# A change to a kernel

A Trainium2 kernel in Tile. Each change is traced through the code before it is run; then its result is given, and at the end why.

## The inputs

From the reference program:

~~~python
D_MODEL = 2048
BATCH = 1
SEQ = 1024
DEPTH = 1
NSA_HEADS = 16
NSA_GROUPS = 4
NSA_HEAD_DIM = 64
NSA_REP = NSA_HEADS // NSA_GROUPS
NSA_WIDTH = NSA_HEADS * NSA_HEAD_DIM
KV_WIDTH = NSA_GROUPS * NSA_HEAD_DIM
CMP_BLOCK = 32
CMP_STRIDE = 16
CMP_HIDDEN = 128
SEL_BLOCK = 64
SEL_TOPK = 8
WINDOW = 512
Q_BLOCK = 128
SSM_WIDTH = 1024
SSM_GROUP = 16
SSM_GROUPS = SSM_WIDTH // SSM_GROUP
SSM_STATE = 64
DT_MIN = 1e-3
DT_MAX = 1e-1
REL_BUCKETS = 32
REL_MAX_DIST = 128
DEEPNORM_ALPHA = (2 * DEPTH) ** 0.25
DEEPNORM_BETA = (8 * DEPTH) ** -0.25
LN_EPS = 1e-5
MASK_VALUE = -1e30
FORCE_VALUE = 1e4
IN_SPLITS = (NSA_WIDTH, 6 * KV_WIDTH, 3 * NSA_HEADS, NSA_WIDTH, SSM_WIDTH, SSM_WIDTH, D_MODEL, D_MODEL)
IN_WIDTH = sum(IN_SPLITS)
kernel_name = 'hybrid_nsa_s5_gated_block'
~~~

The reference program's inputs, by name, type and shape:

~~~text
x: float32 [1, 1024, 2048]
c: float32 [1, 2048]
w_ada: float32 [1, 2048, 6144]
b_ada: float32 [1, 6144]
w_in: float32 [1, 2048, 9776]
rel_bias: float32 [32, 16]
cmp_pos_k: float32 [1, 32, 64]
cmp_pos_v: float32 [1, 32, 64]
w_cmp_k1: float32 [1, 2048, 128]
w_cmp_k2: float32 [1, 128, 64]
w_cmp_v1: float32 [1, 2048, 128]
w_cmp_v2: float32 [1, 128, 64]
ssm_a_re: float32 [1, 64, 64]
ssm_a_im: float32 [1, 64, 64]
ssm_log_dt: float32 [1, 64]
ssm_b_re: float32 [1, 64, 64, 16]
ssm_b_im: float32 [1, 64, 64, 16]
ssm_c_re: float32 [1, 64, 16, 64]
ssm_c_im: float32 [1, 64, 16, 64]
ssm_d: float32 [1, 1024]
w_glu: float32 [1, 1024, 1024]
b_glu: float32 [1, 1024]
w_branch_nsa: float32 [1, 1024, 2048]
w_branch_ssm: float32 [1, 1024, 2048]
w_out: float32 [1, 2048, 2048]
ln_g: float32 [1, 2048]
ln_b: float32 [1, 2048]
~~~

## The kernel

This version passes the check below. Parts that the changes do not touch are left out, as marked.

~~~python
import math
from contextlib import ExitStack
import concourse.bass as bass
from concourse import mybir
F32 = mybir.dt.float32
F32R = mybir.dt.float32r
I32 = mybir.dt.int32
AF = mybir.ActivationFunctionType
ALU = mybir.AluOpType
AX = mybir.AxisListType
PSUM = bass.MemoryType.PSUM
DRAM = bass.MemoryType.DRAM
ADD, SUB, MUL, MAX, MIN = ALU.add, ALU.subtract, ALU.mult, ALU.max, ALU.min
D = 2048
T = 1024
KT = 16
H = 16
G = 4
NB = 8
ALPHA = 2.0 ** 0.25
EPS = 1e-5
NEG = 1e30
# ... lines 23 to 29 stand in the diff
def row_stats(nc, pool, st):
    V, S = nc.vector, nc.scalar
    mv = pool.tile([128, 2], F32, name="mv", tag="mv", bufs=2)
    V.bn_aggr(mv, st)
    v = pool.tile([128, 3], F32, name="rsd", tag="rsd", bufs=2)
    V.tensor_scalar(v[:, 0:1], mv[:, 1:2], EPS, None, op0=ADD)
    V.reciprocal(v[:, 1:2], v[:, 0:1])
    S.activation(v[:, 2:3], v[:, 1:2], AF.Sqrt)
    V.scalar_tensor_tensor(v[:, 1:2], v[:, 2:3], v[:, 2:3], v[:, 0:1], op0=MUL, op1=MUL)
    V.tensor_scalar(v[:, 1:2], v[:, 1:2], -0.5, 1.5, op0=MUL, op1=ADD)
    V.tensor_tensor(mv[:, 1:2], v[:, 2:3], v[:, 1:2], op=MUL)
    return mv
def _hybrid(es, tc, A, out):
    nc = tc.nc
    V, S, P, PE = nc.vector, nc.scalar, nc.gpsimd, nc.tensor
    ld, st_ = nc.sync.dma_start, nc.sync.dma_start
    rd = nc.sync.dma_start
    def f(ap):
        return ap.bitcast(F32)
    dp = es.enter_context(tc.tile_pool(name="dram", bufs=1, space=DRAM))
    def scratch(name, shape):
        return dp.tile(shape, F32, name=name)
    us_d = [scratch(f"us_d{i}", [8, 16, 8, 128]) for i in range(8)]
    y_d = [scratch(f"y_d{i}", [8, 16, 8, 128]) for i in range(8)]
    y2_d = [scratch(f"y2_d{i}", [128, T]) for i in range(8)]
    cin_d = [scratch(f"cin_d{i}", [128, 16, 64]) for i in range(4)]
    q_d = [scratch(f"q_d{i}", [64, 8, T]) for i in range(G)]
    k_d = [[scratch(f"k_d{w}_{g}", [2, 64, T]) for g in range(G)] for w in range(2)]
    v_d = [[[scratch(f"v_d{w}_{g}_{hf}", [128, 4, 128]) for hf in range(2)] for g in range(G)] for w in range(2)]
    za_d = [scratch(f"za_d{i}", [128, T]) for i in range(8)]
    zb_d = [scratch(f"zb_d{i}", [128, T]) for i in range(8)]
    ga_d = [scratch(f"ga_d{i}", [128, T]) for i in range(16)]
    gb_d = [scratch(f"gb_d{i}", [128, T]) for i in range(16)]
    gate_d = scratch("gate_d", [1, D])
    na_d = [scratch(f"na_d{i}", [128, 512]) for i in range(16)]
    m_d = [scratch(f"m_d{i}", [128, 512]) for i in range(16)]
    kcc_d = scratch("kcc_d", [128, G, 64])
    vcc_d = scratch("vcc_d", [64, G, 128])
    tz_d = [scratch(f"tz_d{g}", [4, 128, 384]) for g in range(G)]
    bf_d = scratch("bf_d", [128, 512])
# ... lines 70 to 75 stand in the diff
    ones = cst.tile([128, 128], F32, name="ones")
    V.memset(ones, 1.0)
    bada = cst.tile([128, KT, 2], F32, name="bada")
    ld(bada, A["bada"])
# ... lines 80 to 131 stand in the diff
            for i in range(2):
                V.bn_stats(st6[:, 2 * c + i], t[c][:, 512 * i:512 * i + 512])
        mv = row_stats(nc, p0, st6)
        for c in range(2):
            if c == 0:
                V.tensor_scalar(t[c], t[c], mv[:, 0:1], mv[:, 1:2], op0=SUB, op1=MUL)
            else:
                nm = p0.tile([128, 1], F32, name="nm", tag="nm", bufs=2)
# ... lines 140 to 288 stand in the diff
        ld(oh, A["onehot"][:, 384:])
# ... lines 290 to 303 stand in the diff
            for hf in range(2):
                cs = slice(512 * c + 256 * hf, 512 * c + 256 * hf + 256)
                o = gp[:, 256 * hf:256 * hf + 256]
                for u in range(4):
                    wg = stp.tile([128, 4, 256], F32, name="wg", tag="stg")
                    ld(wg, A["w_gate"][4 * u:4 * u + 4, :, cs].rearrange("k p c -> p k c"))
                    for i in range(4):
                        r = 32 * i
                        PE.matmul(o[r:r + 32], cP[:, 4 * u + i], wg[:, i], start=u == 0, stop=u == 3, tile_position=(0, r))
                    yield
            cs = slice(512 * c, 512 * c + 512)
            s = stage()
            t, b = s[:, :512], s[0:32, 512:]
            S.copy(t, gp)
            S.copy(b, gp[0:32])
            ld(b, A["b_gate"][0:1, cs].to_broadcast([32, 512]))
            g2 = bank()
            PE.matmul(g2[0:32], ones[:, 0:32], t, start=True, stop=True)
# ... lines 322 to 328 stand in the diff
    for n, w in (("ks", 0), ("kw", 1)):
        for i in range(2):
            jobs.append((TILES[n][i], ev_k, w, i))
# ... lines 332 to 387 stand in the diff
    def split(pool, src):
        hi = pool.tile([128, 512], F32R, name="op", tag="op")
        S.copy(hi, src)
        lo = pool.tile([128, 512], F32R, name="op", tag="op")
        V.tensor_tensor(lo, src, f(hi), op=SUB)
        return hi, lo
    def product(w, *sums, rp=None):
        for u in range(2):
            with tc.high_priority(offset=WPRI):
                hi, lo = w_unit(w[:, 4 * u:4 * u + 4], rp=rp)
            for ps, x in sums:
                for j in range(4):
                    k = 4 * u + j
                    PE.matmul(ps, hi[:, j], x[k][0], start=k == 0, stop=False)
                    PE.matmul(ps, hi[:, j], x[k][1], start=False, stop=False)
                    PE.matmul(ps, lo[:, j], x[k][0], start=False, stop=k == 7)
    def fetch(*srcs):
        t, c = stage(), 0
        for x in srcs:
            w = x.shape[-1]
            rd(t[:, c:c + w], x)
            c += w
        return t
    def operand(pool, srcs):
        x = []
        for hi_, lo_ in srcs:
            p = [pool.tile([128, 512], F32R, name="op", tag="op") for _ in range(2)]
            rd(f(p[0]), hi_)
            rd(f(p[1]), lo_)
            x.append(p)
        return x
    halves = [slice(0, 512), slice(512, 1024)]
    def glu(psum, pools, gp):
        x = [[], []]
        for k in range(8):
            t = fetch(y2_d[k])
            for hf in range(2):
                x[hf].append(split(pools[hf], t[:, halves[hf]]))
        for i in range(8):
            ps = [psum(), psum()]
            product(A["w_glu"][i], (ps[0], x[0]), (ps[1], x[1]))
            y2, zb = fetch(y2_d[i]), fetch(zb_d[i])
            for hf in range(2):
                t = gp.tile([128, 512], F32, name="t", tag="gt", bufs=2)
                S.activation(t, ps[hf], AF.Tanh, bias=hb[:, i:i + 1], scale=0.5)
                V.scalar_tensor_tensor(t, t, 1.0, y2[:, halves[hf]], op0=ADD, op1=MUL)
                V.tensor_tensor(t, t, zb[:, halves[hf]], op=MUL)
                hi = gp.tile([128, 512], F32R, name="hi", tag="ghi", bufs=2)
                lo = gp.tile([128, 512], F32R, name="lo", tag="glo", bufs=2)
# ... lines 437 to 455 left out
    def branch_nsa(psum, pool, hf, rp=None):
# ... lines 457 to 466 left out
    def merged(mp, srcs, load=False):
        m = []
        for t in srcs:
            hi = mp.tile([128, 512], F32R, name="m", tag="m")
            lo = mp.tile([128, 512], F32R, name="m", tag="m")
            if load:
                raw = mp.tile([128, 512], F32, name="mraw", tag="mraw", bufs=MR)
# ... lines 474 to 479 left out
    with (tc.tile_pool(name="at2", bufs=1, side="right") as ap,
          tc.tile_pool(name="opx", bufs=16, side="right") as opx, tc.tile_pool(name="aps2", bufs=1, space=PSUM) as aps):
        att = Attention(env, ap, aps, min(qb for _, qb in late), NB, dict(pw=PWB, psl=4, pt=3, s=PS_, t=PT, o=1, q=2, pc=2, k=2))
        def work():
# ... lines 484 to 488 left out
        w, n, grp = work(), 0, None
        for u, (g, qb) in enumerate(late):
            if g != grp:
                att.group(g)
                grp = g
# ... lines 494 to 496 left out
        for _ in w:
            pass
    mp = es.enter_context(tc.tile_pool(name="mp", bufs=32, side="right"))
    tl = es.enter_context(tc.tile_pool(name="tl", bufs=1, side="right"))
# ... lines 501 to 503 left out
    def out_tokens(m, hf, final, ahead=None):
        r = [tl.tile([128, D], F32, name="r", tag="r", bufs=5) for _ in range(4)]
        stt = [tl.tile([128, 4, 6], F32, name="stt", tag="stt", bufs=5) for _ in range(4)]
        def norm(b, last=False):
# ... lines 508 to 516 left out
        def times(a, mk, b, hi, lo, k):
# ... lines 518 to 520 left out
            PE.matmul(a, mk[1][:, t], hi, start=False, stop=k == KT - 1)
        kept = {}
        for c in range(4):
            cs = slice(512 * c, 512 * c + 512)
# ... lines 525 to 527 left out
            for bs in ((0, 1), (2, 3)) if split_up else (range(4),):
                acc = [psum_a() if c % 2 and b > 1 else psum_e() for b in bs]
                for k in range(KT):
                    if k in kept:
                        hi, lo = kept[k]
                    elif split_up and k >= 8:
                        raw = tl.tile([128, 512], F32, name="wraw", tag="wraw", bufs=3)
                        ld(raw, A["w_out"][k][:, cs])
                        hi, lo = kept[k] = split(opd, raw)
                    else:
                        with tc.high_priority(offset=WPRI):
                            hi, lo = w_unit(A["w_out"][k][:, cs], [128, 512], tl)
                    if split_up and k >= 8:
                        continue
                    for b, a in zip(bs, acc):
                        times(a, m[k], b, hi, lo, k)
                for b, a in zip(bs, acc):
                    for k in kept:
                        times(a, m[k], b, *kept[k], k)
                for b, a in zip(bs, acc):
                    x = fetch(A["x"][512 * hf + 128 * b:512 * hf + 128 * b + 128, cs])[:, :512]
                    V.tensor_tensor(r[b][:, cs], a, rows["gate"][:, cs], op=MUL)
# ... lines 550 to 555 left out
            for b in range(4):
                norm(b)
    n_ps = [0]
    def psum_ae():
        n_ps[0] += 1
        return psum_a() if n_ps[0] <= 2 else psum_e()
    m = [merged(mp, branch_nsa(psum_ae, opd, 1, tl))]
    rows = {n: tl.tile([128, D], F32, name=n) for n in ("ln_g", "ln_b", "gate")}
    for c in range(4):
        cs = slice(512 * c, 512 * c + 512)
        for n, t in rows.items():
# ... lines 567 to 573 stand in the diff
        return ap.bitcast(F32)
    def split(name, src, shape, bufs=1):
        hi = cp.tile(shape, F32R, name=name + "h", tag=name + "h", bufs=bufs)
        lo = cp.tile(shape, F32R, name=name + "l", tag=name + "l", bufs=bufs)
        S.copy(hi, src)
        V.tensor_tensor(lo, src, f(hi), op=SUB)
        return hi, lo
    for kind in range(2):
        n = "kv"[kind]
        raw = cp.tile([128, 8, G, 68], F32, name="craw", tag="craw")
        V.memset(raw[:, :, :, 64:68], 0.0)
        pos = cp.tile([128, 8, 2], F32, name="cpos", tag="cpos")
        ld(pos, A["pos_" + n])
        V.tensor_copy(raw[:, :, 0, 64:66], pos)
        for par in range(2):
            for g in range(G):
                rd(raw[64 * par:64 * par + 64, :, g, 0:64], cin_d[2 * kind + g // 2][64 * (g % 2):64 * (g % 2) + 64, par::2])
        t = split("ct", raw, [128, 8, G, 68])
        hid = bank()
# ... lines 593 to 599 stand in the diff
                o = hid[:, :264]
                PE.matmul(o, wh[:, j], a[0], start=i == 0, stop=False)
                PE.matmul(o, wh[:, j], a[1], start=False, stop=False)
                PE.matmul(o, wl[:, j], a[0], start=False, stop=i == 15)
        b = cp.tile([128, 1], F32, name="cb", tag="cb")
        S.copy(b, hid[:, 64:65])
        u_ = cp.tile([128, 256], F32, name="cu", tag="cu")
        V.tensor_scalar(u_.rearrange("p (g n) -> p g n", g=G), hid[:, :264].rearrange("p (g n) -> p g n", g=G)[:, :, 0:64],
                        b, None, op0=ADD)
        z = cp.tile([128, 256], F32, name="cz", tag="cz")
        V.tensor_tensor(z, u_, u_, op=MUL)
        V.tensor_scalar(z, z, 0.044715, 1.0, op0=MUL, op1=ADD)
        V.tensor_tensor(z, z, u_, op=MUL)
        S.activation(z, z, AF.Tanh, scale=math.sqrt(2 / math.pi))
        V.tensor_scalar(u_, u_, 0.5, None, op0=MUL)
        hd = cp.tile([128, G, 64], F32, name="chd", tag="chd")
        V.memset(hd, 0.0)
        V.scalar_tensor_tensor(hd[:, :, 0:NC], z.rearrange("p (g n) -> p g n", g=G)[:, :, 0:NC], 1.0,
                               u_.rearrange("p (g n) -> p g n", g=G)[:, :, 0:NC], op0=ADD, op1=MUL)
        if kind == 0:
            w2 = cp.tile([128, 128], F32, name="cw2", tag="cw2")
            ld(w2, A["w_k2"])
            w2h, w2l = split("cw2", w2, [128, 128])
            hh, hl = split("chs", hd, [128, G, 64])
            o = bank()
            ov = o[:, :256]
            hh, hl = (x.rearrange("p g n -> p (g n)") for x in (hh, hl))
            PE.matmul(ov, w2h, hh, start=True, stop=False)
            PE.matmul(ov, w2h, hl, start=False, stop=False)
            PE.matmul(ov, w2l, hh, start=False, stop=True)
            for i, x in enumerate(split("cko", ov, [128, 256])):
                rows = slice(64 * i, 64 * i + 64)
                st_(kcc_d[rows], f(x)[rows].rearrange("p (g n) -> p g n", g=G))
        else:
            w2 = cp.tile([128, 64], F32, name="cw2v", tag="cw2v")
            ld(w2, A["w_v2"])
            o = bank()
            for g in range(G):
                PE.matmul(o[0:64, 64 * g:64 * g + 64], hd[:, g], w2, start=True, stop=True)
            vo = cp.tile([64, G, 128], F32R, name="cvo")
            ov = o[0:64, :256].rearrange("p (g d) -> p g d", g=G)
            S.copy(vo[:, :, 0:64], ov)
            V.tensor_tensor(vo[:, :, 64:128], ov, f(vo[:, :, 0:64]), op=SUB)
            st_(vcc_d, f(vo))
class Attention:
    def __init__(self, env, pool, pspool, first, end, bufs):
        self.__dict__.update(env)
        self.pool, self.pspool, self.end, self.bufs = pool, pspool, end, bufs
        self.NK = 128 * end
        self.first = first
# ... lines 650 to 658 left out
    def tl(self, name, shape, dt=F32, kind=None, n=1):
        return self.pool.tile(shape, dt, name=name, tag=name, bufs=self.bufs.get(kind, n) if kind else n)
    def psum(self, tag):
        return self.pspool.tile([128, 512], F32, name="p" + tag, tag="p" + tag, bufs=self.bufs[tag])
    def group(self, g):
        V, rd, NK = self.nc.vector, self.rd, self.NK
        self.g = g
        def f(ap):
            return ap.bitcast(F32)
        if self.first == 0:
            self.window_keys(0, NK)
        self.KS = self.tl("ks", [128, NK], F32R, "k")
        rd(f(self.KS), self.k_d[0][g].rearrange("i d t -> (i d) t")[:, :NK])
        self.BN = self.tl("bn", [128, 4, 256], F32, "kv")
        t = self.tz_d[g]
        rd(self.BN, bass.AP(tensor=t.tensor, offset=t.offset + 127, ap=[[383, 128], [384 * 128, 4], [1, 256]]))
        self.VC = self.tl("vc", [64, 128], F32R, "kv")
        rd(f(self.VC), self.vcc_d[:, g])
        if self.BF is None:
            self.BF = self.tl("bf", [128, 384])
            t = self.bf_d
            rd(self.BF, bass.AP(tensor=t.tensor, offset=t.offset + 127, ap=[[511, 128], [1, 384]]))
        nb = NK // 128
        self.VS = self.tl("vs", [128, nb, 128], F32R, "kv")
        self.VW = self.tl("vw", [128, nb, 128], F32R, "kv")
        for v, t in ((self.VW, self.v_d[1][g]), (self.VS, self.v_d[0][g])):
            for hf in range(2):
                c = slice(4 * hf, min(4 * hf + 4, nb))
                rd(f(v)[:, c], t[hf][:, :c.stop - c.start])
        self.BC = self.tl("bc", [128, 4, 120 - 8 * self.first], F32, "kv")
        V.memset(self.BC[:, :, 0:48], 0.0)
        V.memset(self.BC[:, :, 63:], NEG)
        V.tensor_copy(self.BC[:, :, 48:63], self.BN[:, :, 31:256:16])
# ... lines 692 to 696 left out
    def scores(self, q, h, K, c0, total, cut):
        PE = self.nc.tensor
# ... lines 699 to 706 left out
    def unit(self, qb):
        nc, g = self.nc, self.g
        V, S, PE, P = nc.vector, nc.scalar, nc.tensor, nc.gpsimd
        rd, st_ = self.rd, self.st
        def f(ap):
            return ap.bitcast(F32)
# ... lines 713 to 715 left out
        za = self.tl("za", [128, 2, 128], F32, "q")
# ... lines 717 to 807 left out
        def flip(srcs, n):
            tp = self.psum("t")
# ... lines 810 to 833 left out
        def weigh(pr, blocks, rest=0):
            while len(blocks) > rest:
                bl = blocks[:2]
                del blocks[:2]
                hl = flip([t[h][:, 128 * i:128 * i + 128] for t, i, _ in bl for h in (2 * pr, 2 * pr + 1)], 128)
# ... lines 839 to 891 left out
        V.scalar_tensor_tensor(t, t, 0.5, za, op0=MUL, op1=MUL)
        hl = self.tl("ptl", [128, 512], F32R, "pt").rearrange("p (i r t) -> p i r t", i=2, r=2)
        hi, lo = hl[:, 0], hl[:, 1]
        S.copy(hi, t)
        V.tensor_tensor(lo, t, f(hi), op=SUB)
# ... lines 897 to 906 left out
TILES = _tiles()
class Ssm:
    def __init__(self, nc, tc, A, sc, ident, ld, rd, st_):
        self.nc, self.tc, self.A, self.sc = nc, tc, A, sc
        self.ident, self.ld, self.rd, self.st_ = ident, ld, rd, st_
    def tables(self, tp):
        nc, sc, A, ld = self.nc, self.sc, self.A, self.ld
        V, S = nc.vector, nc.scalar
        n_ = [0]
        turn = [False]
        def t():
            n_[0] += 1
            if turn[0]:
                return tp.tile([128, 32], F32, name="sst", tag="sst", bufs=20)
            return tp.tile([128, 32], F32, name=f"ss{n_[0]}")
# ... lines 922 to 925 left out
        def ts(a, s1, op0, s2=None, op1=None, o=None):
# ... lines 927 to 960 left out
        _, dt = exp(ldt)
# ... lines 962 to 981 left out
        ts(nr, 1.0, ADD, o=PW[0][:, :, 1])
        tt(mag, sn, MUL, PW[1][:, :, 1])
        lam = [[PW[i][:, :, j] for i in range(2)] for j in range(9)]
        turn[0] = True
        for j in range(2, 9):
            cmul(lam[j], lam[j // 2], lam[j - j // 2])
        turn[0] = False
# ... lines 989 to 994 left out
        rd = t()
# ... lines 996 to 1005 left out
        turn[0] = True
# ... lines 1007 to 1022 left out
    def block(self, sp, bank, b, us_d, y_d, y2_d, stage):
        nc, A, ld, rd, st_, ident = self.nc, self.A, self.ld, self.rd, self.st_, self.ident
        V, S, PE = nc.vector, nc.scalar, nc.tensor
        al = slice(4 * b, 4 * b + 4)
        def tl(tag, shape):
            return sp.tile(shape, F32, name=tag, tag=tag)
# ... lines 1029 to 1037 left out
        t1, t2 = tl("t1", [128, 4, 8, 16]), tl("t2", [128, 4, 8, 16])
        x1, x2 = tl("x1", [128, 4, 16]), tl("x2", [128, 4, 16])
# ... lines 1040 to 1050 left out
        def last(a):
# ... lines 1052 to 1055 left out
        tt(t1, mid(bb[0]), RV[0], MUL)
        tt(t2, mid(bb[1]), RV[1], MUL)
        tt(E[0], t1, t2, SUB)
        tt(t1, mid(bb[0]), RV[1], MUL)
        tt(t2, mid(bb[1]), RV[0], MUL)
        tt(E[1], t1, t2, ADD)
        W = [tl(f"v{i}", full) for i in range(2)]
        tt(t1, mid(C[0]), PW[0], MUL)
        tt(t2, mid(C[1]), PW[1], MUL)
        lo, hi = slice(0, 64), slice(64, 128)
        for h, rows in enumerate((lo, hi)):
            tt(W[h][lo], t1[rows], t2[rows], SUB)
        tt(t1, mid(C[0]), PW[1], MUL)
        tt(t2, mid(C[1]), PW[0], MUL)
        for h, rows in enumerate((lo, hi)):
            V.scalar_tensor_tensor(W[h][hi], t1[rows], -1.0, t2[rows], op0=MUL, op1=SUB)
# ... lines 1072 to 1076 left out
        kp = bank()
        ET = [tl(f"et{i}", [128, 4, 128]) for i in range(2)]
        for i in range(2):
            tp = bank()
            for a in range(4):
                PE.transpose(tp[:, 128 * a:128 * a + 128], E[i][:, a].rearrange("p s c -> p (s c)"), ident[:, :128])
            S.copy(ET[i], tp.rearrange("p (a x) -> p a x", a=4))
# ... lines 1084 to 1088 left out
        S.copy(ka[:, :112], kp[:, :112])
        V.scalar_tensor_tensor(ka[:, 112:128], self.dm, self.d[:, b:b + 1], kp[:, 112:128], op0=MUL, op1=ADD)
        Tz = tl("w4", [128, 8, 8, 16])
        for hf in range(2):
            wp = bank()
            for j in range(4):
                off = 16 * (7 - (4 * hf + j))
                PE.transpose(wp[:, 128 * j:128 * j + 128], ka[:, off:off + 128], ident[:, :128])
            S.copy(Tz[:, :, 4 * hf:4 * hf + 4], wp.rearrange("p (t g c) -> p g t c", t=4, g=8))
        X = [bank(), bank()]
        for i in range(2):
            for a in range(4):
# ... lines 1101 to 1107 stand in the diff
        for j in range(7):
            n = 1 << j
            u = [self.UP[i][:, al, j:j + 1].to_broadcast([128, 4, n]) for i in range(2)]
            a, c = slice(0, n), slice(n, 2 * n)
            tt(tv[0][:, :, a], R[0][:, :, a], u[0], MUL)
            tt(tv[1][:, :, a], R[1][:, :, a], u[1], MUL)
            tt(R[0][:, :, c], tv[0][:, :, a], tv[1][:, :, a], SUB)
            tt(tv[0][:, :, a], R[0][:, :, a], u[1], MUL)
            tt(tv[1][:, :, a], R[1][:, :, a], u[0], MUL)
            tt(R[1][:, :, c], tv[0][:, :, a], tv[1][:, :, a], ADD)
        Xv = [x.rearrange("p (a m) -> p a m", a=4) for x in X]
        Gt = [tl(f"e{i}", [128, 4, 128]) for i in range(2)]
        tt(tv[0], Xv[0], R[0], MUL)
        tt(tv[1], Xv[1], R[1], MUL)
        tt(Gt[0], tv[0], tv[1], ADD)
        tt(tv[0], Xv[1], R[0], MUL)
        tt(tv[1], Xv[0], R[1], MUL)
        tt(Gt[1], tv[0], tv[1], SUB)
        Sc = [tl(f"et{i}", [128, 4, 128]) for i in range(2)]
        for i in range(2):
            for a in range(4):
                V.tensor_tensor_scan(Sc[i][:, a], self.rho[:, 4 * b + a:4 * b + a + 1].to_broadcast([128, 128]),
                                     Gt[i][:, a], 0.0, MUL, ADD)
        Hs = [tl(f"e{i}", [128, 4, 128]) for i in range(2)]
        tt(tv[0], Sc[0], R[0], MUL)
        tt(tv[1], Sc[1], R[1], MUL)
        for h, rows in enumerate((lo, hi)):
            tt(Hs[h][lo], tv[0][rows], tv[1][rows], SUB)
        tt(tv[0], Sc[1], R[0], MUL)
        tt(tv[1], Sc[0], R[1], MUL)
        for h, rows in enumerate((lo, hi)):
            tt(Hs[h][hi], tv[0][rows], tv[1][rows], ADD)
        ysb = None
        Y = [bank(), bank()]
# ... lines 1142 to 1148 left out
        for h in range(2):
            S.copy(yp[:, :, h], Y[h].rearrange("p (a m) -> p a m", a=4))
        st_(y_d.rearrange("t c g m -> (t c) (g m)"), ysb.rearrange("p g m -> p (g m)"))
        y = tl("gy", [128, T])
# ... lines 1153 to 1155 left out
        V.tensor_scalar(z, z, 0.044715, 1.0, op0=MUL, op1=ADD)
        tt(z, z, y, MUL)
        S.activation(z, z, AF.Tanh, scale=math.sqrt(2 / math.pi))
# ... lines 1159 to 1163 left out
def _layout(inputs):
# ... lines 1165 to 1170 left out
    wa = i["w_ada"][0]
# ... lines 1172 to 1178 left out
    us = w[:, ng + 48 + 1024:ng + 48 + 2048][:, perm]
# ... lines 1180 to 1212 left out
    oh = np.zeros((32, 768), np.float32)
# ... lines 1214 to 1221 left out
    for qb in range(4, 8):
# ... lines 1223 to 1234 left out
def kernel(**inputs):
# ... lines 1236 to 1240 left out
    aps = {k[3:]: nc.dram_tensor(k, v.shape, mybir.dt.from_np(v.dtype), kind="ExternalInput").ap()
# ... lines 1242 to 1247 left out
~~~

## The check

Each version is built for the chip and then run in the instruction-level simulator with its race detector on. The run must end, and the outputs must be finite and agree with the reference within bounds. A version can fail by a data race, a semaphore race, a deadlock, NaN or inf, wrong values, a read of memory that it has not written, or a refusal by the build. The simulator fills memory that was never written with NaN and refuses most reads of bytes that still belong to an earlier tile. Tile gives a tile its slot at its first write; tiles of one tag take their slots in the order in which the code first writes them, while other ready work may be reordered; a deadlock over slots is found when the kernel is built.

## Change 1, to the kernel above

~~~diff
--- before.py
+++ after.py
@@ -23,7 +23,7 @@
 WPRI = 300
 PS_, PT, PWB, WR = 3, 2, 4, 2
 MR = 2
-EARLY = (6, 6, 6, 4)
+EARLY = (5, 5, 5, 5)
 def hybrid_kernel(tc, A, out):
     with ExitStack() as es:
         _hybrid(es, tc, A, out)
@@ -70,6 +70,9 @@
     ob_d = [[scratch(f"ob_d{hf}_{i}", [2, 128, 512]) for i in range(8)] for hf in range(2)]
     oa_d = [[scratch(f"oa_d{hf}_{g}", [2, 128, 2, 512]) for g in range(G)] for hf in range(2)]
     mb_d = [scratch(f"mb_d{i}", [128, 512]) for i in range(16)]
+    hc_d = [[scratch(f"hc_d{i}_{j}", [7, 128, 2, 512]) for j in range(4)] for i in range(2)]
+    pt_d = [scratch(f"pt_d{i}", [128, T]) for i in range(76)]
+    png_d = scratch("png_d", [128, T])
     cst = es.enter_context(tc.tile_pool(name="cst", bufs=1))
     ident = cst.tile([128, 128], F32, name="ident")
     ld(ident, A["ident"])
@@ -80,52 +83,158 @@
     mods = cst.tile([128, KT, 2], F32, name="mods")
     gts = cst.tile([128, NB, 48], F32, name="gts")
     wp = es.enter_context(tc.tile_pool(name="wp", bufs=3))
-    stp = es.enter_context(tc.tile_pool(name="st", bufs=3))
-    p1 = ExitStack()
-    xh = p1.enter_context(tc.tile_pool(name="xh", bufs=32, side="right"))
+    stp = es.enter_context(tc.tile_pool(name="st", bufs=4))
+    psa = es.enter_context(tc.tile_pool(name="psa", bufs=2, space=PSUM))
+    rawp = []
     def w_unit(src, shape=[128, 4, 128], rp=None):
-        raw = (rp or wp).tile([128, 512], F32, name="wraw", tag="wraw", bufs=3 if rp else WR)
+        raw = (rp or rawp[0]).tile([128, 512], F32, name="wraw", tag="wraw", bufs=3 if rp else WR)
         if len(shape) == 3:
             raw = raw.rearrange("p (k c) -> p k c", k=4)
         ld(raw, src)
+        return w_split(raw, shape)
+    def w_split(raw, shape=[128, 4, 128]):
         hi = wp.tile(shape, F32R, name="whi", tag="whi")
         S.copy(hi, raw)
         lo = wp.tile(shape, F32R, name="wlo", tag="wlo")
         V.tensor_tensor(lo, raw, f(hi), op=SUB)
         return hi, lo
-    hhi, hlo = [None] * KT, [None] * KT
-    w_in = A["w_in"]
-    def mm6(ps, k, hi, lo, ku):
-        a = k == 0
-        z = k == KT - 1
-        for hf in range(2):
-            c = slice(512 * hf, 512 * hf + 512)
-            PE.matmul(ps[hf], hi[:, ku], hhi[k][:, c], start=a, stop=False)
-            PE.matmul(ps[hf], hi[:, ku], hlo[k][:, c], start=False, stop=False)
-        for hf in range(2):
-            c = slice(512 * hf, 512 * hf + 512)
-            PE.matmul(ps[hf], lo[:, ku], hhi[k][:, c], start=False, stop=z)
     def stage(dt=F32):
         return stp.tile([128, T], dt, name="stg", tag="stg")
-    sc_cm = tc.tile_pool(name="sc", bufs=1)
-    sc = sc_cm.__enter__()
-    cP = sc.tile([128, KT, 32], F32, name="cP")
+    p1 = ExitStack()
+    hcp = p1.enter_context(tc.tile_pool(name="hc", bufs=28, side="right"))
+    psb = p1.enter_context(tc.tile_pool(name="psb", bufs=2, space=PSUM))
+    wk = p1.enter_context(tc.tile_pool(name="wk", bufs=3, side="right"))
+    w_in = A["w_in"]
+    turn = [0]
+    def psum_a():
+        return psa.tile([128, 512], F32, name="pa", tag="d")
+    def dbank():
+        turn[0] ^= 1
+        return (psa if turn[0] else psb).tile([128, 512], F32, name="dps", tag="d")
+    def acc():
+        return wk.tile([128, 512], F32, name="acc", tag="acc", bufs=2)
+    lh, rh = slice(0, 512), slice(512, 1024)
+    hc = {}
+    B11, B21, B22, T4, T1, T2, T3 = range(7)
+    PRODUCTS = ((B11, "a", True), (T2, "b", True), (T1, "e", True), (T3, "b", False),
+                (B22, "e", False), (B21, "a", False), (T4, "b", False))
+    def combine(x0, x1, put, to=None):
+        b11, b12, b21, b22 = x0[:, lh], x0[:, rh], x1[:, lh], x1[:, rh]
+        t1, t2 = acc(), acc()
+        P.tensor_tensor(t1, b12, b11, op=SUB)
+        P.tensor_tensor(t2, b22, t1, op=SUB)
+        P.tensor_tensor(b12, b22, b12, op=SUB)
+        for i, x in ((B11, b11), (T2, t2), (T1, t1), (T3, b12), (B22, b22), (B21, b21), (T4, t2)):
+            if i == T4:
+                P.tensor_tensor(t2, b21, t2, op=SUB)
+            d = put(i)
+            S.copy(d[:, 0], x)
+            V.tensor_tensor(d[:, 1], x, f(d[:, 0]), op=SUB)
+            if to is not None:
+                st_(to[i], f(d))
+    def keep(j):
+        def put(i):
+            d = hcp.tile([128, 2, 512], F32R, name="hc", tag="hc")
+            hc[i, j] = d
+            return d
+        return put
+    def fetch_h(half):
+        for i, _, _ in PRODUCTS:
+            for j in range(4):
+                d = hc[i, j] = hcp.tile([128, 2, 512], F32R, name="hc", tag="hc")
+                rd(f(d), hc_d[half][j][i])
+    def weights(wis, half):
+        c = []
+        for wi in wis:
+            t = wk.tile([128, 8, 128], F32, name="wr", tag="wr")
+            ld(t, w_in[wi][:, 8 * half:8 * half + 8])
+            c.append(t)
+        a11, a12, a21, a22 = c[0][:, 0::2], c[0][:, 1::2], c[1][:, 0::2], c[1][:, 1::2]
+        s3 = wk.tile([128, 4, 128], F32, name="ws", tag="ws", bufs=1)
+        P.tensor_tensor(s3, a11, a21, op=SUB)
+        yield w_split(a11)
+        P.tensor_tensor(a11, a22, s3, op=SUB)
+        yield w_split(a11)
+        P.tensor_tensor(a21, a21, a22, op=ADD)
+        yield w_split(a21)
+        yield w_split(s3)
+        P.tensor_tensor(a11, a12, a11, op=SUB)
+        yield w_split(a11)
+        yield w_split(a12)
+        yield w_split(a22)
+    def product(ps, i, hi, lo, first):
+        for j in range(4):
+            bh, bl = hc[i, j][:, 0], hc[i, j][:, 1]
+            PE.matmul(ps, hi[:, j], bh, start=first and j == 0, stop=False, skip_group_check=True)
+            PE.matmul(ps, hi[:, j], bl, start=False, stop=False, skip_group_check=True)
+            PE.matmul(ps, lo[:, j], bh, start=False, stop=j == 3, skip_group_check=True)
+    def dense(pair, half, last):
+        wis = [p[0] for p in pair]
+        w = weights(wis, half)
+        y = [stage(), stage()]
+        if last:
+            for t, wi in zip(y, wis):
+                rd(t, pt_d[wi])
+        c11, c12, c21, c22 = y[0][:, lh], y[0][:, rh], y[1][:, lh], y[1][:, rh]
+        ps = {}
+        s1 = acc() if last else c21
+        for n, (i, b, first) in enumerate(PRODUCTS):
+            with tc.high_priority(offset=WPRI):
+                hi, lo = next(w)
+            if first:
+                ps[b] = dbank()
+            product(ps[b], i, hi, lo, first)
+            if n == 1:
+                S.copy(s1, ps["a"])
+                if last:
+                    u2 = acc()
+                    V.tensor_tensor(u2, ps["b"], s1, op=ADD)
+                    P.tensor_tensor(c12, c12, u2, op=ADD)
+                else:
+                    V.tensor_tensor(c12, ps["b"], s1, op=ADD)
+            elif n == 2:
+                if last:
+                    V.tensor_tensor(c22, ps["e"], c22, op=ADD)
+                else:
+                    S.copy(c22, ps["e"])
+            elif n == 3:
+                u3 = acc()
+                V.tensor_tensor(u3, ps["b"], s1, op=ADD)
+                P.tensor_tensor(c22, c22, u3, op=ADD)
+                if last:
+                    P.tensor_tensor(c21, c21, s1, op=ADD)
+            elif n == 4:
+                V.tensor_tensor(c12, ps["e"], c12, op=ADD)
+            elif n == 5:
+                if last:
+                    V.tensor_tensor(c11, ps["a"], c11, op=ADD)
+                else:
+                    S.copy(c11, ps["a"])
+            elif n == 6:
+                V.tensor_tensor(c21, ps["b"], c21, op=ADD)
+        for t, (wi, ev, *args) in zip(y, pair):
+            if last:
+                ev(t, *args)
+            else:
+                st_(pt_d[wi], t)
+    cp_cm = tc.tile_pool(name="cpl", bufs=1, side="right")
+    cpl = cp_cm.__enter__()
+    cP = cpl.tile([128, KT, 32], F32, name="cP")
     ld(cP, A["c"])
-    ssm = Ssm(nc, tc, A, sc, ident, ld, rd, st_)
-    sct_cm = tc.tile_pool(name="sct", bufs=1)
-    sct = sct_cm.__enter__()
+    xk_cm = tc.tile_pool(name="xk", bufs=10, side="right")
+    xk = xk_cm.__enter__()
     s0 = ExitStack()
     p0 = s0.enter_context(tc.tile_pool(name="p0", bufs=1))
-    pp = s0.enter_context(tc.tile_pool(name="pp0", bufs=1, space=PSUM))
-    NS = 3
-    units = []
-    def load_wa(n):
-        wa = (stp if n % 7 % 2 else p0).tile([128, 2, 512], F32, name="wa", tag="stg" if n % 7 % 2 else "wa", bufs=3 if n % 7 % 2 else 4)
-        ld(wa, A["w_ss"][n // 8][:, 2 * (n % 8):2 * (n % 8) + 2])
+    pp = s0.enter_context(tc.tile_pool(name="pp0", bufs=2, space=PSUM))
+    n_wa = [0]
+    def load_wa(j, n):
+        n_wa[0] += 1
+        wa = stp.tile([128, 2, 512], F32, name="wa", tag="stg")
+        ld(wa, A["w_ss"][j][:, 2 * n:2 * n + 2])
         return wa
     xn, was = [], {}
     for b in range(NB):
-        t = xh.tile([128, T], F32, name=f"xa{b}", tag="xh"), xh.tile([128, T], F32, name=f"xb{b}", tag="xh")
+        t = [hcp.tile([128, T], F32, name="xn", tag="hc") for _ in range(2)]
         st6 = p0.tile([128, 4, 6], F32, name="st6", tag="st6", bufs=2)
         for c in range(2):
             ld(t[c], A["x"][128 * b:128 * b + 128, T * c:T * c + T])
@@ -140,149 +249,117 @@
                 V.tensor_scalar(nm, mv[:, 0:1], mv[:, 1:2], -1.0, op0=MUL, op1=MUL)
                 S.activation(t[c], t[c], AF.Identity, bias=nm, scale=mv[:, 1:2])
         xn.append(t)
-        if b > 1:
-            was[b - 2] = load_wa(b - 2)
-    xs = [(p0 if k == KT - 1 else xh).tile([128, T], F32, name=f"x{k}", tag="x15" if k == KT - 1 else "xh")
-          for k in range(KT)]
+        if b > 3:
+            was[b - 4] = load_wa(0, b - 4)
+    xs = [(hcp if k < 6 else xk).tile([128, T], F32, name="x", tag="hc" if k < 6 else "xk") for k in range(KT)]
     for hf in range(2):
         for k in range(KT):
-            tp = pp.tile([128, 512], F32, name="tp", tag="st", bufs=6)
+            tp = pp.tile([128, 512], F32, name="tp", tag="tp")
             for b in range(4):
                 PE.transpose(tp[:, 128 * b:128 * b + 128], xn[4 * hf + b][k // 8][:, 128 * (k % 8):128 * (k % 8) + 128], ident[:, :128])
             S.copy(xs[k][:, 512 * hf:512 * hf + 512], tp)
-    for k in range(0, KT, 2):
-        mp = pp.tile([128, 512], F32, name="mp", tag="mp", bufs=2)
+    def modulate(j):
+        mp = pp.tile([128, 512], F32, name="mp", tag="mp")
         for n in range(8):
-            wa = was.pop(4 * k + n) if 4 * k + n in was else load_wa(4 * k + n)
+            wa = was.pop(8 * j + n) if 8 * j + n in was else load_wa(j, n)
             for i in range(2):
                 r = 32 * (2 * n % 4 + i)
                 PE.matmul(mp[r:r + 32], cP[:, 2 * n + i], wa[:, i], start=n < 2, stop=n > 5, tile_position=(0, r))
-        pm = p0.tile([128, 512], F32, name="pm", tag="pm", bufs=1)
+        pm = acc()
         S.copy(pm, mp)
+        k = 2 * j
         for i in range(4):
             PE.matmul(mp[:, i:i + 1], pm[:, 128 * i:128 * i + 128], ones[:, :1], start=True, stop=True)
         V.tensor_tensor(mods[:, k:k + 2], mp[:, :4].rearrange("p (k i) -> p k i", k=2), bada[:, k:k + 2], op=ADD)
         V.tensor_scalar(mods[:, k:k + 2, 0:1], mods[:, k:k + 2, 0:1], 1.0, None, op0=ADD)
-        if k % 4 == 0:
-            units.append([w_unit(w_in[TILES["us"][i]][:, k:k + 4]) for i in range(NS)])
-    acc = [[pp.tile([128, 512], F32, name="acc", tag="st", bufs=6) for _ in range(2)] for _ in range(NS)]
-    for k in range(KT):
-        V.tensor_scalar(xs[k], xs[k], mods[:, k, 0:1], mods[:, k, 1:2], op0=MUL, op1=ADD)
-        hhi[k] = xh.tile([128, T], F32R, name=f"hhi{k}", tag="xh")
-        S.copy(hhi[k], xs[k])
-        hlo[k] = xh.tile([128, T], F32R, name=f"hlo{k}", tag="xh")
-        V.tensor_tensor(hlo[k], xs[k], f(hhi[k]), op=SUB)
-        for i in range(NS):
-            mm6(acc[i], k, *units[k // 4][i], k % 4)
-    ssm.tables(sct)
-    def ev_us(ps, i):
-        s = stage()
-        sv_ = s.rearrange("p (s m) -> p s m", s=8)
-        for hf in range(2):
-            S.copy(sv_[:, :, 64 * hf:64 * hf + 64], ps[hf].rearrange("p (m s) -> p s m", s=8))
-        st_(us_d[i].rearrange("s c g m -> (c g) s m"), sv_)
-    for i in range(NS):
-        ev_us(acc[i], i)
-    s0.close()
-    sct_cm.__exit__(None, None, None)
-    psa = es.enter_context(tc.tile_pool(name="psa", bufs=2, space=PSUM))
-    psb = p1.enter_context(tc.tile_pool(name="psb", bufs=2, space=PSUM))
-    turn = [0]
-    def psum_a():
-        return psa.tile([128, 512], F32, name="pa", tag="d")
-    def pair():
-        turn[0] ^= 1
-        return [(psa if turn[0] else psb).tile([128, 512], F32, name="dps", tag="d") for _ in range(2)]
-    pss_cm = tc.tile_pool(name="pss", bufs=4, space=PSUM)
-    pss = pss_cm.__enter__()
-    side = iter(())
-    def dense(wi, ev, *a):
-        ps = pair()
-        for u in range(4):
-            with tc.high_priority(offset=WPRI):
-                hi, lo = w_unit(w_in[wi][:, 4 * u:4 * u + 4])
-            for ku in range(4):
-                mm6(ps, 4 * u + ku, hi, lo, ku)
-            next(side, None)
-        ev(ps, *a)
+        for k in (2 * j, 2 * j + 1):
+            V.tensor_scalar(xs[k], xs[k], mods[:, k, 0:1], mods[:, k, 1:2], op0=MUL, op1=ADD)
+    for j in range(4):
+        modulate(j)
+        combine(xs[2 * j], xs[2 * j + 1], keep(j))
     def bank():
         return pss.tile([128, 512], F32, name="sps", tag="s")
-    def ev_cin(ps, i):
+    def ev_us(y, i):
+        s = stage()
+        S.copy(s.rearrange("p (s m) -> p s m", s=8), y.rearrange("p (m s) -> p s m", s=8))
+        st_(us_d[i].rearrange("s c g m -> (c g) s m"), s.rearrange("p (s m) -> p s m", s=8))
+    def ev_cin(y, i):
         s = stage()
         v = s.rearrange("p (b m) -> p b m", b=16)
-        for hf in range(2):
-            S.copy(v[:, :, 32 * hf:32 * hf + 32], ps[hf].rearrange("p (m b) -> p b m", b=16))
+        S.copy(v, y.rearrange("p (m b) -> p b m", b=16))
         st_(cin_d[i], v)
-    def ev_split(ps, scale):
-        hi, lo = stage(F32R), stage(F32R)
-        for hf in range(2):
-            c = slice(512 * hf, 512 * hf + 512)
-            S.mul(hi[:, c], ps[hf], scale)
-            V.scalar_tensor_tensor(lo[:, c], ps[hf], scale, f(hi[:, c]), op0=MUL, op1=SUB)
-        return f(hi), f(lo)
-    def ev_q(ps, i):
-        hi, lo = ev_split(ps, -0.125)
+    def ev_split(y, scale):
+        hi = stage(F32R)
+        S.mul(hi, y, scale)
+        lo = y.bitcast(F32R)
+        V.scalar_tensor_tensor(lo, y, scale, f(hi), op0=MUL, op1=SUB)
+        return f(hi), y
+    def ev_q(y, i):
+        hi, lo = ev_split(y, -0.125)
         for j in range(2):
             h = 2 * i + j
             st_(q_d[h // 4][:, h % 4], hi[64 * j:64 * j + 64])
             st_(q_d[h // 4][:, 4 + h % 4], lo[64 * j:64 * j + 64])
-    def ev_k(ps, w, i):
-        hi, lo = ev_split(ps, 1.0)
+    def ev_k(y, w, i):
+        hi, lo = ev_split(y, 1.0)
         for j in range(2):
             st_(k_d[w][2 * i + j][0], hi[64 * j:64 * j + 64])
             st_(k_d[w][2 * i + j][1], lo[64 * j:64 * j + 64])
-    def ev_v(ps, w, i):
-        s = stage()
-        for hf in range(2):
-            S.copy(s[:, 512 * hf:512 * hf + 512], ps[hf])
+    def ev_v(y, w, i):
         for hf in range(2):
             tp = bank()
             for b in range(4):
-                PE.transpose(tp[:, 128 * b:128 * b + 128], s[:, 512 * hf + 128 * b:512 * hf + 128 * b + 128], ident[:, :128])
+                PE.transpose(tp[:, 128 * b:128 * b + 128], y[:, 512 * hf + 128 * b:512 * hf + 128 * b + 128], ident[:, :128])
             vt = stp.tile([128, 2, 4, 128], F32R, name="vt", tag="stg")
             tv = tp.rearrange("p (b g d) -> p g b d", b=4, g=2)
             S.copy(vt[:, :, :, 0:64], tv)
             V.tensor_tensor(vt[:, :, :, 64:128], tv, f(vt[:, :, :, 0:64]), op=SUB)
             for j in range(2):
                 st_(v_d[w][2 * i + j][hf], f(vt[:, j]))
-    def ev_silu2(ps, dst):
+    def ev_silu2(y, dst):
         s = stage()
-        for hf in range(2):
-            c = slice(512 * hf, 512 * hf + 512)
-            S.activation(s[:, c], ps[hf], AF.Tanh, scale=0.5)
-            V.scalar_tensor_tensor(s[:, c], s[:, c], 1.0, ps[hf], op0=ADD, op1=MUL)
-        st_(dst, s)
-    def ev_tanh(ps, dst):
+        S.activation(s, y, AF.Tanh, scale=0.5)
+        V.scalar_tensor_tensor(y, s, 1.0, y, op0=ADD, op1=MUL)
+        st_(dst, y)
+    def ev_tanh(y, dst):
+        S.activation(y, y, AF.Tanh, scale=0.5)
+        st_(dst, y)
+    def dense_ng(half, last):
+        raw = wk.tile([128, 8, 64], F32, name="wng", tag="wr")
+        ld(raw, A["w_ng"][:, 8 * half:8 * half + 8])
+        hl = []
+        for i in range(2):
+            t = wp.tile([128, 4, 128], F32R, name="whl", tag="whi")
+            S.copy(t[:, :, 0:64], raw[:, i::2])
+            V.tensor_tensor(t[:, :, 64:128], raw[:, i::2], f(t[:, :, 0:64]), op=SUB)
+            hl.append(t)
         s = stage()
-        for hf in range(2):
-            S.activation(s[:, 512 * hf:512 * hf + 512], ps[hf], AF.Tanh, scale=0.5)
-        st_(dst, s)
-    def dense_ng():
-        ps = pair()
-        for u in range(4):
-            raw = wp.tile([128, 4, 64], F32, name="wng", tag="wraw", bufs=WR)
-            ld(raw, A["w_ng"][:, 4 * u:4 * u + 4])
-            hl = wp.tile([128, 4, 128], F32R, name="whl", tag="whi")
-            S.copy(hl[:, :, 0:64], raw)
-            V.tensor_tensor(hl[:, :, 64:128], raw, f(hl[:, :, 0:64]), op=SUB)
-            for ku in range(4):
-                k = 4 * u + ku
-                for hf in range(2):
-                    c = slice(512 * hf, 512 * hf + 512)
-                    PE.matmul(ps[hf], hl[:, ku], hhi[k][:, c], start=k == 0, stop=False)
-                    PE.matmul(ps[hf], hl[:, ku], hlo[k][:, c], start=False, stop=k == KT - 1)
-        s = stage()
+        if last:
+            rd(s, png_d)
+        for c, ops in ((lh, ((0, B11), (1, B21))), (rh, ((0, B11), (0, T1), (1, B22)))):
+            ps = dbank()
+            n = 0
+            for i, x in ops:
+                for j in range(4):
+                    for part in range(2):
+                        n += 1
+                        PE.matmul(ps, hl[i][:, j], hc[x, j][:, part], start=n == 1, stop=n == 8 * len(ops))
+            if last:
+                V.tensor_tensor(s[:, c], ps, s[:, c], op=ADD)
+            else:
+                S.copy(s[:, c], ps)
+        if not last:
+            st_(png_d, s)
+            return
         low = stp.tile([64, T], F32, name="low", tag="stg")
-        for hf in range(2):
-            c = slice(512 * hf, 512 * hf + 512)
-            S.copy(low[:, c], ps[hf][64:128])
-            V.tensor_tensor(s[0:64, c], ps[hf][0:64], low[:, c], op=ADD)
+        S.copy(low, s[64:128])
+        V.tensor_tensor(s[0:64], s[0:64], low, op=ADD)
         tp = bank()
         for b in range(NB):
             PE.transpose(tp[:, 64 * b:64 * b + 64], s[0:64, 128 * b:128 * b + 128], ident[0:64, 0:64])
         S.activation(gts, tp.rearrange("p (b c) -> p b c", b=NB)[:, :, 0:48], AF.Tanh, scale=0.5)
         V.tensor_scalar(gts, gts, 0.5, 0.5, op0=MUL, op1=ADD)
-    with tc.tile_pool(name="t5", bufs=1) as t5:
+    def t5_steps(t5):
         rb = t5.tile([32, H], F32, name="rb")
         ld(rb, A["rel_bias"])
         oh = t5.tile([32, 384], F32, name="oh")
@@ -290,14 +367,16 @@
         mk = t5.tile([128, 768], F32, name="mk")
         ld(mk, A["dist_mask"][0:1, :].to_broadcast([128, 768]))
         st_(bf_d, mk[:, :512])
-        rbx = t5.tile([32, H, 128], F32, name="rbx")
-        V.tensor_copy(rbx, rb.unsqueeze(2).to_broadcast([32, H, 128]))
         for h in range(H):
+            rbx = t5.tile([32, 128], F32, name="rbx", tag="rbx", bufs=2)
+            V.tensor_copy(rbx, rb[:, h:h + 1].to_broadcast([32, 128]))
             tp = bank()
-            PE.matmul(tp[:, :384], rbx[:, h], oh, start=True, stop=True)
+            PE.matmul(tp[:, :384], rbx, oh, start=True, stop=True)
             ln = t5.tile([128, 384], F32, name="ln", tag="ln", bufs=2)
             V.tensor_tensor(ln, tp[:, :384], mk[:, 384:], op=ADD)
             st_(tz_d[h // 4][h % 4], ln)
+            if h % 4 == 3:
+                yield
     def gate_steps():
         for c in range(4):
             gp = bank()
@@ -322,7 +401,7 @@
             V.tensor_tensor(b, b, g2[0:32], op=ADD)
             st_(gate_d[:, cs], b[0:1])
     jobs = []
-    for i in range(NS, 8):
+    for i in range(8):
         jobs.append((TILES["us"][i], ev_us, i))
     for n, i in (("kc", 0), ("kc", 1), ("vc", 2), ("vc", 3)):
         jobs.append((TILES[n][i % 2], ev_cin, i))
@@ -332,56 +411,96 @@
     for n, w in (("vs", 0), ("vw", 1)):
         for i in range(2):
             jobs.append((TILES[n][i], ev_v, w, i))
-    n_group = []
-    for i in range(0, 8, 2):
-        for j in (i, i + 1):
-            jobs.append((TILES["q"][j], ev_q, j))
-        for j in (i, i + 1):
-            jobs.append((TILES["za"][j], ev_silu2, za_d[j]))
-        n_group.append(len(jobs))
+    for i in range(8):
+        jobs.append((TILES["q"][i], ev_q, i))
+    for i in range(8):
+        jobs.append((TILES["za"][i], ev_silu2, za_d[i]))
+    n_one = len(jobs) // 2
     for i in range(16):
         jobs.append((TILES["ga"][i], ev_tanh, ga_d[i]))
     for i in range(16):
         jobs.append((TILES["gb"][i], ev_tanh, gb_d[i]))
     for i in range(8):
         jobs.append((TILES["zb"][i], ev_silu2, zb_d[i]))
+    pairs = [jobs[i:i + 2] for i in range(0, len(jobs), 2)]
+    one, two = pairs[:n_one], pairs[n_one:]
+    for n in range(4):
+        dense(one[n], 0, False)
+        modulate(4 + n)
+    s0.close()
+    pss_cm = tc.tile_pool(name="pss", bufs=4, space=PSUM)
+    pss = pss_cm.__enter__()
+    def passing(i):
+        return stage(F32R).rearrange("p (i t) -> p i t", i=2)
+    gate = gate_steps()
+    for n in range(4, n_one):
+        dense(one[n], 0, False)
+        j = n - 4
+        if j < 4:
+            combine(xs[8 + 2 * j], xs[9 + 2 * j], passing, hc_d[1][j])
+        elif j < 8:
+            for i in range(7):
+                st_(hc_d[0][j - 4][i], f(hc[i, j - 4]))
+        if j == 3:
+            xk_cm.__exit__(None, None, None)
+        if j >= 4:
+            for _ in range(3):
+                next(gate, None)
+    dense_ng(0, False)
+    with tc.tile_pool(name="t5", bufs=1) as t5:
+        for _ in t5_steps(t5):
+            pass
+    with tc.high_priority(offset=WPRI):
+        fetch_h(1)
+    sc_cm = tc.tile_pool(name="sc", bufs=1)
+    sc = sc_cm.__enter__()
+    ssm = Ssm(nc, tc, A, sc, ident, ld, rd, st_)
+    with tc.tile_pool(name="sct", bufs=1) as sct:
+        ssm.tables(sct)
     sp_cm = tc.tile_pool(name="sp", bufs=1)
     sp = sp_cm.__enter__()
-    side = gate_steps()
-    n = 0
-    for b in range(8):
-        for _ in range(3 if b == 0 else 2):
-            dense(*jobs[n])
-            n += 1
-        ssm.block(sp, bank, b, us_d[b], y_d[b], y2_d[b], stage)
-    for _ in side:
+    for n in range(n_one):
+        dense(one[n], 1, True)
+        if n % 2:
+            b = n // 2
+            if b < 8:
+                ssm.block(sp, bank, b, us_d[b], y_d[b], y2_d[b], stage)
+        next(gate, None)
+    for _ in gate:
         pass
+    cp_cm.__exit__(None, None, None)
+    dense_ng(1, True)
     sp_cm.__exit__(None, None, None)
     sc_cm.__exit__(None, None, None)
-    while n < n_group[0]:
-        dense(*jobs[n])
-        n += 1
     with tc.tile_pool(name="cp", bufs=1) as cp:
-        compress(nc, cp, A, bank, cin_d, kcc_d, vcc_d, ld, rd, st_)
-    dense_ng()
+        compress(nc, cp, A, bank, cin_d, kcc_d, vcc_d, ld, rd, st_, w_split)
     pss_cm.__exit__(None, None, None)
     env = dict(nc=nc, A=A, ld=ld, rd=rd, st=st_, ident=ident, gts=gts, k_d=k_d, v_d=v_d, kcc_d=kcc_d,
                vcc_d=vcc_d, q_d=q_d, za_d=za_d, tz_d=tz_d, bf_d=bf_d, oa_d=oa_d)
     late = [(g, qb) for g in range(G) for qb in range(EARLY[g], NB)]
     with tc.tile_pool(name="at", bufs=1) as ap, tc.tile_pool(name="aps", bufs=1, space=PSUM) as aps:
         att = Attention(env, ap, aps, 0, max(EARLY), dict(pw=2, psl=2, pt=2, s=2, t=1, o=1))
-        for g in range(G):
-            while n < n_group[g]:
-                dense(*jobs[n])
+        work = [(p, 1, False) for p in two]
+        work += [None] + [(p, 0, True) for p in two]
+        early = [(g, qb) for g in range(G) for qb in range(EARLY[g])]
+        n, grp = 0, None
+        def step():
+            if work[n] is None:
+                with tc.high_priority(offset=WPRI):
+                    fetch_h(0)
+            else:
+                dense(*work[n])
+        for u, (g, qb) in enumerate(early):
+            if g != grp:
+                att.group(g)
+                grp = g
+            att.unit(qb)
+            while n < (u + 1) * len(work) // len(early):
+                step()
                 n += 1
-            att.group(g)
-            for qb in range(EARLY[g]):
-                att.unit(qb)
     opd = es.enter_context(tc.tile_pool(name="opd", bufs=16))
-    while n < len(jobs):
-        dense(*jobs[n])
-        n += 1
     p1.close()
+    rawp.append(es.enter_context(tc.tile_pool(name="rawp", bufs=WR)))
     hb = cst.tile([128, 8], F32, name="hb")
     ld(hb, A["b_glu"])
     V.tensor_scalar(hb, hb, 0.5, None, op0=MUL)
@@ -567,7 +686,7 @@
             rd(t[:, cs], (gate_d if n == "gate" else A[n])[0:1, cs].to_broadcast([128, 512]))
     out_tokens(m[0], 1, False, lambda: m.append(merged(mp, m_d, True)))
     out_tokens(m[1], 0, True)
-def compress(nc, cp, A, bank, cin_d, kcc_d, vcc_d, ld, rd, st_):
+def compress(nc, cp, A, bank, cin_d, kcc_d, vcc_d, ld, rd, st_, w_split):
     V, S, PE = nc.vector, nc.scalar, nc.tensor
     NC = 63
     def f(ap):
@@ -593,7 +712,7 @@
         for u in range(4):
             w = cp.tile([128, 4, 128], F32, name="cw1", tag="cw1", bufs=2)
             ld(w, A[f"w_{n}1"][:, 4 * u:4 * u + 4])
-            wh, wl = split("cw", w, [128, 4, 128], 2)
+            wh, wl = w_split(w)
             for j in range(4):
                 i = 4 * u + j
                 a = [x[:, i % 8, :, i // 8:i // 8 + 66] for x in t]
@@ -1101,7 +1220,8 @@
                 for h in range(2):
                     PE.matmul(X[i][64 * h:64 * h + 64, 128 * a:128 * a + 128], ET[i][:, a, 64 * h:64 * h + 64],
                               U[:, 2 * a + h], start=True, stop=True)
-        R = [tl(f"rot{i}", [128, 4, 128]) for i in range(2)]
+        rot = tl("gy", [128, 2, 4, 128])
+        R = [rot[:, i] for i in range(2)]
         V.memset(R[0][:, :, 0:1], 1.0)
         V.memset(R[1][:, :, 0:1], 0.0)
         tv = [t.rearrange("p a s c -> p a (s c)") for t in (t1, t2)]
~~~

### Trace

1. Hunks in order.
   - EARLY becomes (5,5,5,5).
   - DRAM tiles `hc_d`, `pt_d` (76) and `png_d` are added.
   - `stp` goes from 3 to 4 bufs and `wraw` moves out of `wp`. `psa`/`psb` open early. `xh` gives way to `hcp` (28), `wk`, `cpl` and `xk`.
   - `mm6` gives way to `combine`, `weights`, `product` and a seven-product `dense`.
   - Modulation becomes `modulate(j)`. The ev_* functions read SBUF `y`, and `dense_ng` works per half.
   - `t5` uses a rotating `rbx`. The jobs become 18 + 20 pairs, run in two K halves.
   - `rawp` opens after `p1.close()`. `compress` takes `w_split`. `rot` shares tag "gy".

2. Is the seven-product algebra right? With a11, a12 the even and odd k of the first output tile, the weights are: a11; S2 = a22-(a11-a21); S1 = a21+a22; S3; S4 = a12-S2; a12; a22. The partners are B11, T2 = b22-t1, T1 = b12-b11, T3 = b22-b12, B22, B21, and b21-T2, which is minus the usual T4.
   - Bank a: P1, then P1+P2.
   - Bank b: P6, P6+P7, P6+P7-P4.
   - Bank e: P5, P5+P3.
   - c12 = P1+P6, then `+ps["e"]`. c22 = P5+(P1+P6+P7). c21 = P1+P6+P7-P4. c11 = P1+P2.

   All four are the correct blocks. In the `last` form c21 receives `s1` at n=3 and bank b at n=6, so the earlier half is added once.

3. Do the in-place updates hit live data? `P.tensor_tensor(a11, a22, s3)` follows `yield w_split(a11)`, whose copy and subtract are recorded first. a21 changes after s3 has read it. In `combine`, b12 becomes T3 after t1 was formed, and t2 is rewritten only when i == T4, after its T2 split. Ordered by tile access history. All GpSimd operands here are SBUF; PSUM is read only by S and V, with one PSUM input each.

4. PSUM accumulation: bank a is read at n=1 and continued at n=5 with start=False. The Trainium skill's PSUM page says such a matmul adds where the written bit is set. Only one group lives in each bank, and S/V reads leave the bits alone. Three tiles are live per dense out of four slots: trip 0 takes psa, psb, psa and trip 1 takes psb, psa, psb. Trip 1's "b" waits for a or e of trip 0, both of which finish without it. Banks total psa 2 + psb 2 + pp0 (tp 2, mp 2) = 8, later pss 4 or aps 2+1+1.

5. Can tag "hc" deadlock? Written in order: 16 xn, xs[0..5], then 28 pieces. After the transposes 22 slots are free. j=0,1,2 take 21; j=3 needs 7 and finds 1 plus the six xs released by combines 0 to 2. Exactly 28, with no piece waiting on itself. xs[6..15] fill `xk`'s 10. `fetch_h` reuses slots whose last readers are earlier matmuls, so there is no cycle.

6. Tag "acc" (2): s1, u2, u3. u2 is freed by the add into c12, so u3 has a slot while s1 still lives; slots come from a free pool. Tag "stg" (4): y0, y1 plus at most two per ev; ev_v's vt tiles are freed by their stores. The four preloaded wa tiles are consumed in order. "wr" needs 2 of 3.

7. First SBUF peak, in bytes: hc 114688, wk 12288+4096+2048 = 18432, cpl 2048, xk 40960, wp 12288, stp 16384, cst 2848, p0 below 512. The sum is about 208,100, against about 212,800. It fits.

8. Does the ssm phase fit? Before: 131072+16384+12288+2848 = 162592, leaving about 50,200 for sc+sp. After: 135168+12288+16384+2848 = 166688, leaving about 46,100. The need falls by cP 2048 and rot 4096, so at most about 44,100. `cp` has about 48,200 and loses 8192 of cw tiles. `at` loses 2048 of room, while ks, vs and vw shrink by 512 each; some of its other tiles are left out, so its sum cannot be formed.

9. Tail: m 65536, mraw 4096, r 40960, stt 480, rows 24576, wraw 6144, opd 32768, cst 2848, wp 12288, stp 16384, rawp 4096 = 210176. Slack is about 2,650, and the hidden lines would have to add only small statistics. The at2 phase gains 4096 of stp; its sum cannot be formed.

10. Pool stack order: right side hcp, wk, cpl, xk. xk closes at j == 3 after the last `combine`. cpl closes after `for _ in gate: pass`, and gate is cP's last reader. `p1.close()` then takes wk, psb, hcp.

11. Name rebinding: a later `def product(w, *sums, rp=None)` and `def work()` replace the new names. Every `dense` and `step` call runs before those definitions. `rawp[0]` is first used after its append. `pss` is assigned before any ev calls `bank()`.

12. Data before reads: hc_d[1][0..3] is stored at n=4..7 and hc_d[0] at n=8..11, all 28 each, before `fetch_h(1)`. `one` runs half 0, then half 1. `two` runs half 1, then `fetch_h(0)`, then half 0. pt_d[wi] is written once before each `rd`. us_d[b] is needed at n=2b+1: pairs 0 and 1 give us 0..3 by n=1, and all eight are done by n=3. 20 units × 41 work items reach 41 at u=19.

13. `dense_ng`: the left half uses B11 and B21; the right half uses B11+T1 = b12 and B22. The n counts of 16 and 24 match `8 * len(ops)`. `rot` under "gy" is last read for Hs, before y is fetched from y_d, which depends on Hs. Gate holds one bank during block 0, leaving three; the pair X or Y fits.

14. EARLY 5: late units have first=5, and BC is 80 columns wide, so `63:` stays valid. Output half 0 needs only qb 0..3, which are all early.

15. No fault follows from the printed lines. The riskiest access is PSUM "a" being continued after it was read, closed by start=False with `skip_group_check=True` plus tracked ordering. What remains open is space in the attention pools, and rounding from the extra additions. The forecast is a pass.

Verdict before the run: it passes the check (chance of passing: 77 in 100).

### Result

The version passed the check. It also gave the right result on a Trainium2 chip.

## Why change 1 passed

A near version produced NaN or inf:

~~~text
NonfiniteError: hc_d1_0_245 has 131072 nan elements, 100%
~~~

From that version to this one:

~~~diff
--- before.py
+++ after.py
@@ -119,5 +119,5 @@
     PRODUCTS = ((B11, "a", True), (T2, "b", True), (T1, "e", True), (T3, "b", False),
                 (B22, "e", False), (B21, "a", False), (T4, "b", False))
-    def combine(x0, x1, put):
+    def combine(x0, x1, put, to=None):
         b11, b12, b21, b22 = x0[:, lh], x0[:, rh], x1[:, lh], x1[:, rh]
         t1, t2 = acc(), acc()
@@ -131,4 +131,6 @@
             S.copy(d[:, 0], x)
             V.tensor_tensor(d[:, 1], x, f(d[:, 0]), op=SUB)
+            if to is not None:
+                st_(to[i], f(d))
     def keep(j):
         def put(i):
@@ -429,10 +431,6 @@
     pss_cm = tc.tile_pool(name="pss", bufs=4, space=PSUM)
     pss = pss_cm.__enter__()
-    def put_off(j):
-        def put(i):
-            d = stage(F32R).rearrange("p (i t) -> p i t", i=2)
-            late.append((hc_d[1][j][i], d))
-            return d
-        return put
+    def passing(i):
+        return stage(F32R).rearrange("p (i t) -> p i t", i=2)
     gate = gate_steps()
     for n in range(4, n_one):
@@ -440,6 +438,5 @@
         j = n - 4
         if j < 4:
-            late = []
-            combine(xs[8 + 2 * j], xs[9 + 2 * j], put_off(j))
+            combine(xs[8 + 2 * j], xs[9 + 2 * j], passing, hc_d[1][j])
         elif j < 8:
             for i in range(7):
~~~

The easiest place to break is the second K half. `combine` for j 0 to 3 in the `n_one` loop uses `passing`, which keeps nothing: each piece is a `stg` tile with four slots, and seven pieces are made per j. The only lasting copy is `hc_d[1][j]`, written by `st_(to[i], f(d))` right after both halves of `d` are filled. `fetch_h(1)` later reads all 28 pieces with `rd(f(d), hc_d[half][j][i])`. Tile tracks both accesses, so the load follows the store.

In the near version `put_off` only appended `(hc_d[1][j][i], d)` to `late`, and the code has no line that stores from that list; the next `late = []` discards it. `hc_d[1]` was thus never written. The message names `hc_d1_0_245`, prefix i=1, j=0, with 131072 NaN: 128 × 2 × 512, one piece, the amount one `rd` in `fetch_h(1)` takes. That this load raised it is likely, since the message names no instruction.

The rule that memory never written holds NaN comes from the check; the missing writer comes from the code. Half 0 was safe: `keep` retains its pieces in `hc`, and `st_(hc_d[0][j - 4][i], f(hc[i, j - 4]))` stores them.

The trace in hindsight. The forecast was right. Step 12 decided it: `hc_d[1]` stored at n=4 to 7, 28 pieces, before `fetch_h(1)`. It gave the order without quoting `st_(to[i], f(d))`, and the last step ranked the continued PSUM bank as riskiest instead.

Recounted: 28 `hc` slots at j=3; 207,648 bytes plus `p0` in step 7; about 44,100 against about 46,100; 210176 in the tail; 18 and 20 pairs; 41 work items over 20 units; 32 gate yields with 31 taken by block 0 (30 before the last loop), so one bank is still held there.

Steps 8, 9, 13 and 14 leaned partly on left-out lines. The result settles the attention pools' space and the rounding of the extra additions for the tested inputs.

To carry over. When a change moves operands out of kept tiles into DRAM scratch for a later phase, find for each scratch tile the store that actually runs before the first load; a list that records a pending store writes nothing unless some line drains it.
